# A change to a kernel

A Trainium2 kernel in Tile. Each change is traced through the code before it is run; then its result is given, and at the end why.

## The inputs

From the reference program:

~~~python
D_MODEL = 1024
BATCH = 1
SEQ = 512
DEPTH = 1
DEC_BATCH = 8
DEC_SEQ = 16
PAST_LEN = 1024
CHUNK = 64
Q_BLOCK = 128
RET_HEADS = 4
RET_KEY_DIM = 128
RET_VAL_DIM = 256
FOX_HEADS = 8
FOX_HEAD_DIM = 64
D_FF = 2816
PLE_DIM = 256
N_BRANCH = 2
ROPE_BASE = 10000.0
EPS = 1e-6
RET_QK_W = RET_HEADS * RET_KEY_DIM
RET_V_W = RET_HEADS * RET_VAL_DIM
FOX_W = FOX_HEADS * FOX_HEAD_DIM
IN_SIZES = (RET_QK_W, RET_QK_W, RET_V_W, RET_V_W, FOX_W, FOX_W, FOX_W, FOX_HEADS, N_BRANCH * D_MODEL)
IN_COLS = RET_QK_W * 2 + RET_V_W * 2 + FOX_W * 3 + FOX_HEADS + N_BRANCH * D_MODEL
kernel_name = "hybrid_retention_fox_streaming_step"
_drawn_inputs = setup_inputs
def setup_inputs(seed: int = 0) -> dict:
    key = jax.random.key(seed)
    ks = jax.random.split(key, 32)
    f32 = jnp.float32
    def nrm(k, shape, scale):
        return jax.random.normal(k, shape, f32) * scale
    def gain(k, shape):
        return 1.0 + 0.05 * jax.random.normal(k, shape, f32)
    return {
        'x_prompt': nrm(ks[0], (BATCH, SEQ, D_MODEL), 1.0),
        'x_sample': nrm(ks[1], (DEC_BATCH, DEC_SEQ, D_MODEL), 1.0),
        'p_prompt': nrm(ks[2], (DEPTH, BATCH, SEQ, PLE_DIM), 1.0),
        'p_sample': nrm(ks[3], (DEPTH, DEC_BATCH, DEC_SEQ, PLE_DIM), 1.0),
        'state_ret': nrm(ks[4], (DEPTH, DEC_BATCH, RET_HEADS, RET_KEY_DIM, RET_VAL_DIM), 0.1),
        'cache_fox_k': nrm(ks[5], (DEPTH, DEC_BATCH, PAST_LEN, FOX_HEADS, FOX_HEAD_DIM), 1.0),
        'cache_fox_v': nrm(ks[6], (DEPTH, DEC_BATCH, PAST_LEN, FOX_HEADS, FOX_HEAD_DIM), 1.0),
        'cache_fox_logf': jax.nn.log_sigmoid(2.0 + jax.random.normal(ks[7], (DEPTH, DEC_BATCH, PAST_LEN, FOX_HEADS), f32)),
        'norm_ffn1_g': gain(ks[8], (DEPTH, D_MODEL)),
        'ffn1_w_in': nrm(ks[9], (DEPTH, D_MODEL, 2 * D_FF), D_MODEL ** -0.5),
        'ffn1_w_out': nrm(ks[10], (DEPTH, D_FF, D_MODEL), D_FF ** -0.5),
        'norm_mix_g': gain(ks[11], (DEPTH, D_MODEL)),
        'w_in_mix': nrm(ks[12], (DEPTH, D_MODEL, IN_COLS), D_MODEL ** -0.5),
        'b_forget': 1.0 + 0.1 * jax.random.normal(ks[13], (DEPTH, FOX_HEADS), f32),
        'q_norm_g': gain(ks[14], (DEPTH, FOX_HEAD_DIM)),
        'k_norm_g': gain(ks[15], (DEPTH, FOX_HEAD_DIM)),
        'w_br_ret': nrm(ks[16], (DEPTH, RET_V_W, D_MODEL), RET_V_W ** -0.5),
        'w_br_fox': nrm(ks[17], (DEPTH, FOX_W, D_MODEL), FOX_W ** -0.5),
        'w_out': nrm(ks[18], (DEPTH, D_MODEL, D_MODEL), D_MODEL ** -0.5),
        'norm_ffn2_g': gain(ks[19], (DEPTH, D_MODEL)),
        'ffn2_w_in': nrm(ks[20], (DEPTH, D_MODEL, 2 * D_FF), D_MODEL ** -0.5),
        'ffn2_w_out': nrm(ks[21], (DEPTH, D_FF, D_MODEL), D_FF ** -0.5),
        'norm_ple_g': gain(ks[22], (DEPTH, D_MODEL)),
        'w_ple': nrm(ks[23], (DEPTH, PLE_DIM, D_MODEL), PLE_DIM ** -0.5),
        'w_ple_gate': nrm(ks[24], (DEPTH, D_MODEL, D_MODEL), D_MODEL ** -0.5),
    }
def setup_inputs(seed=0):
    import zlib
    import numpy as np
    out = dict(_drawn_inputs(seed))
    spreads = {}
    factors = {'cache_fox_logf': 3.866, 'q_norm_g': 6.945, 'norm_ffn2_g': 3.352, 'norm_ple_g': 148.66}
    for name, (base, spread) in spreads.items():
        noise = np.random.default_rng([zlib.crc32(name.encode()), seed]).standard_normal(out[name].shape)
        drawn = base * np.exp(spread * noise) if base else spread * noise
        out[name] = __import__('jax').numpy.asarray(drawn.astype(out[name].dtype))
    for name, factor in factors.items():
        out[name] = (out[name] * factor).astype(out[name].dtype)
    return out
~~~

## The kernel

This version passes the check below. Parts that the changes do not touch are left out, as marked.

~~~python
import heapq
from contextlib import ExitStack
import numpy as np
import concourse.bass as bass
import concourse.tile as tile
from concourse import mybir
from concourse._compat import with_exitstack
F32 = mybir.dt.float32
F32R = mybir.dt.float32r
I32 = mybir.dt.int32
AF = mybir.ActivationFunctionType
ALU = mybir.AluOpType
AX = mybir.AxisListType
PSUM = bass.MemoryType.PSUM
DRAM = bass.MemoryType.DRAM
P = 128
D = 1024
KC = D // P
S = 512
NB = 8
L = 16
T = S + NB * L
TB = T // P
H2 = T // 2
HALVES = (slice(0, H2), slice(H2, T))
PAST = 1024
RH, DK, DV = 4, 128, 256
FH, FD = 8, 64
DFF = 2816
NF = DFF // P
F_GROUPS = (4, 4, 3)
PLE = 256
EPS = 1e-6
NEG = -1.0e30
CHUNK = 64
ROPE_BASE = 10000.0
FSCALE = FD ** -0.5
O_RQ, O_RK, O_RV, O_RG = 0, 512, 1024, 2048
O_FQ, O_FK, O_FV, O_ZG = 3072, 3584, 4096, 4616
LEAD = 30.0
FILL_P0, FILL_P1, FILL_S, FILL_R, FILL_B = 1.6, 1.6, 10.0, 3.0, 8.0
SM = {}
# ... lines 43 to 49 left out
SM_COLS = _at
def _gammas():
    return 1.0 - 2.0 ** (-5.0 - np.arange(RH, dtype=np.float64))
def shape_constants():
# ... lines 54 to 60 left out
    def put(name, a):
        lo, hi = SM[name]
        sm[: a.shape[0], lo:hi] = a
# ... lines 64 to 75 left out
    scale = DK ** -0.5
# ... lines 77 to 91 left out
        same = (q[None, :] // CHUNK) == (i[:, None] // CHUNK)
# ... lines 93 to 97 left out
    pos = np.concatenate([np.arange(S), PAST + np.tile(np.arange(L), NB)]).astype(f32)
# ... lines 99 to 112 left out
def kernel_body(
    ctx: ExitStack, tc: tile.TileContext,
    x_prompt, x_sample, p_prompt, p_sample, state_ret, cache_k, cache_v, cache_logf,
    norm_ffn1_g, ffn1_w_in, ffn1_w_out, norm_mix_g, w_in_mix, b_forget, q_norm_g, k_norm_g,
    w_br_ret, w_br_fox, w_out, norm_ffn2_g, ffn2_w_in, ffn2_w_out, norm_ple_g, w_ple, w_ple_gate,
    c_small, c_rmask, c_smask, c_gq, c_rope, c_sel,
    y_prompt, y_sample, o_state_p, o_fk_p, o_fv_p, o_lf_p, o_state_s, o_fk_s, o_fv_s, o_lf_s,
):
    nc = tc.nc
    gam = [float(v) for v in _gammas()]
    const = ctx.enter_context(tc.tile_pool(name="const", bufs=1))
    wp = ctx.enter_context(tc.tile_pool(name="wp", bufs=1))
    bp = ctx.enter_context(tc.tile_pool(name="bp", bufs=1))
    tp = ctx.enter_context(tc.tile_pool(name="tp", bufs=1))
    pp = ctx.enter_context(tc.tile_pool(name="pp", bufs=1, space=PSUM))
    dp = ctx.enter_context(tc.tile_pool(name="dp", bufs=1, space=DRAM))
    NBLK, NKV, NATT, NTMP, NRAW, NW, NTINY = 28, 12, 8, 10, 3, 4, 24
    uid = [0]
    def nm(base):
        uid[0] += 1
        return f"{base}_{uid[0]}"
    slots = {"blk": NBLK, "kv": NKV, "att": NATT}
    def blk(shape=(P, T), dt=F32, tag="blk"):
        n = 1
        for s in shape[1:]:
            n *= s
        assert n <= T
        return bp.tile(list(shape), dt, tag=tag, name=nm(tag), bufs=slots[tag])
    def tmp(shape=(P, H2), dt=F32):
        return bp.tile(list(shape), dt, tag="tmp", name=nm("tmp"), bufs=NTMP)
    def tiny(n):
        return tp.tile([P, n], F32, tag=f"tiny{8 if n <= 8 else 40}", name=nm("ty"), bufs=NTINY if n <= 8 else 12)
    def bank(tag="pa"):
        return pp.tile([P, 512], F32, tag=tag, name=nm(tag), bufs=6 if tag == "pa" else 2)
    def pair(tag="pa"):
        return [bank(tag), bank(tag)]
    clock, issued = [0.0], []
    def tick(inst, us):
        clock[0] += us
        if not issued or clock[0] - issued[-1][0] > 1.0:
            issued.append((clock[0], inst.ins.name))
    def mm(out, lhsT, rhs, start, stop, **kw):
        n = 1
        for d in rhs.shape[1:]:
            n *= d
        i = nc.tensor.matmul(out, lhsT, rhs, start=start, stop=stop, **kw)
        tick(i, max(n, 256) / 2400.0 if rhs.dtype == F32R else n / 600.0)
    def load(out, in_, lead=LEAD, queue=None):
        i = (queue or nc.sync).dma_start(out, in_)
        at = clock[0] - lead
        name = next((nm_ for c, nm_ in reversed(issued) if c <= at), None)
        if name is not None:
            tc.add_manual_dep(i.ins, name, mybir.DependencyInfo(mybir.DependencyClass.NoSync, mybir.DependencyReason.SCHED_ONLY), reason="no tile taken too soon")
    sm = const.tile([P, SM_COLS], F32, name="sm")
    nc.scalar.dma_start(sm[:, :P], c_small[:, :P])
    cs = {k: sm[:, lo:hi] for k, (lo, hi) in SM.items()}
    ident = cs["ident"]
    ones = const.tile([P, P], F32, name="ones")
    nc.vector.memset(ones, 1.0)
    def transpose(out, in_):
        tick(nc.tensor.transpose(out, in_, ident[: in_.shape[0], : in_.shape[0]]), 0.11)
    gains = const.tile([P, 4, KC], F32, name="gains")
    gain_src = (norm_ffn1_g, norm_mix_g, norm_ffn2_g, norm_ple_g)
    def load_gain(n):
        nc.scalar.dma_start(gains[:, n, :], gain_src[n][0].rearrange("(c p) -> p c", p=P))
    load_gain(0)
    def raw_unit(src, kc, n):
        r = wp.tile([P, kc, n], F32, tag="raw", name=nm("raw"), bufs=NRAW)
        nc.sync.dma_start(r, src.rearrange("(c p) n -> p c n", p=P))
        return r
    def split_w(raw):
        kc, n = raw.shape[1], raw.shape[2]
        hi = wp.tile([P, kc, n], F32R, tag="wh", name=nm("wh"), bufs=NW)
        lo = wp.tile([P, kc, n], F32R, tag="wl", name=nm("wl"), bufs=NW)
        nc.scalar.copy(hi, raw)
        nc.vector.tensor_tensor(lo, raw, hi, op=ALU.subtract)
        return hi, lo
    def split_x(hi, lo, src):
        nc.scalar.copy(hi, src)
        nc.vector.tensor_tensor(lo, src, hi, op=ALU.subtract)
    def gemm_t(ps, w, xs, k0=0, first=True, last=True):
        wh, wl = w
        kc = wh.shape[1]
        for k in range(kc):
            xh, xl = xs[k0 + k]
            for n, (a, b) in enumerate(((wh, xh), (wh, xl), (wl, xh))):
                for hf in range(2):
                    mm(ps[hf][:, :H2], a[:, k, :], b[:, HALVES[hf]],
                       first and k == 0 and n == 0, last and k == kc - 1 and n == 2)
    def gemm_n(out, w, xs, t, k0=0, first=True, last=True):
        wh, wl = w
        kc = wh.shape[1]
        tok = slice(t * P, (t + 1) * P)
        for k in range(kc):
            xh, xl = xs[k0 + k]
            for n, (a, b) in enumerate(((xh, wh), (xh, wl), (xl, wh))):
                mm(out, a[:, tok], b[:, k, :], first and k == 0 and n == 0, last and k == kc - 1 and n == 2)
    def parts(ts):
        out = []
        for t in ts:
            hi, lo = blk(dt=F32R), blk(dt=F32R)
            split_x(hi, lo, t)
            out.append((hi, lo))
        return out
    def rsqrt_mean(src, n, inv):
        v, y, a = tiny(n), tiny(n), tiny(n)
        nc.vector.tensor_scalar(v, src, inv, EPS, op0=ALU.mult, op1=ALU.add)
        yi = y.bitcast(I32)
        nc.vector.tensor_scalar(yi, v.bitcast(I32), 1, None, op0=ALU.logical_shift_right)
        nc.vector.tensor_scalar(yi, yi, -1.0, float(0x5F3759DF), op0=ALU.mult, op1=ALU.add)
        for _ in range(3):
            nc.vector.tensor_tensor(a, y, y, op=ALU.mult)
            nc.vector.scalar_tensor_tensor(a, a, -0.5, v, op0=ALU.mult, op1=ALU.mult)
            nc.vector.scalar_tensor_tensor(y, a, 1.5, y, op0=ALU.add, op1=ALU.mult)
        return y
    def spread(rt):
        b0, b1 = bank(), bank()
        for t in range(TB):
            dst = b0[:, t * P:(t + 1) * P] if t < 4 else b1[:, :P]
            mm(dst, rt[:, t:t + 1].to_broadcast([P, P]), ident, True, True)
        return b0, b1
    def norm(x, n, want_rows=True):
        xs = []
        acc = blk()
        for c in range(KC):
            g = gains[:, n, c:c + 1]
            hi, lo = blk(dt=F32R), blk(dt=F32R)
            nc.scalar.activation(hi, x[c], AF.Copy, scale=g)
            nc.vector.scalar_tensor_tensor(lo, x[c], g, hi, op0=ALU.mult, op1=ALU.subtract)
            xs.append((hi, lo))
            if c == 0:
                nc.scalar.activation(acc, x[c], AF.Square)
            else:
                sq = blk()
                nc.scalar.activation(sq, x[c], AF.Square)
                nc.vector.tensor_tensor(acc, acc, sq, op=ALU.add)
        ps = bank()
        for t in range(TB):
            mm(ps[:, t:t + 1], acc[:, t * P:(t + 1) * P], ones[:, 0:1], True, True)
        rt = rsqrt_mean(ps[:, :TB], TB, 1.0 / D)
        rtok = const.tile([P, TB], F32, name=nm("rtok"))
        nc.vector.tensor_copy(rtok, rt)
        rb = None
        if want_rows:
            b0, b1 = spread(rtok)
            rb = blk()
            nc.scalar.copy(rb[:, :S], b0)
            nc.scalar.copy(rb[:, S:], b1[:, :P])
        return xs, rtok, rb
    def ffn(x, n, w_in, w_o, ahead=()):
        xs, _, rb = norm(x, n)
        pair0 = 0
        for npair in F_GROUPS:
            acts = []
            for pr in range(pair0, pair0 + npair):
                raws = ahead if pr == 0 and ahead else [raw_unit(w_in[:, off + pr * 256: off + (pr + 1) * 256], KC, 256) for off in (0, DFF)]
                for f in range(2):
                    psg, psu = pair(), pair()
                    gemm_t(psg, split_w(raws[0][:, :, f * P:(f + 1) * P]), xs)
                    gemm_t(psu, split_w(raws[1][:, :, f * P:(f + 1) * P]), xs)
                    na = len(acts)
                    ah, al = (blk(dt=F32R, tag="kv" if na < 6 else "att" if na < 10 else "blk") for _ in range(2))
                    for hf, sl in enumerate(HALVES):
                        g, a = tmp(), tmp()
                        nc.vector.tensor_tensor(g, psg[hf][:, :H2], rb[:, sl], op=ALU.mult)
                        nc.scalar.activation(g, g, AF.Silu)
                        nc.vector.tensor_tensor(a, g, psu[hf][:, :H2], op=ALU.mult)
                        split_x(ah[:, sl], al[:, sl], a)
                    acts.append((ah, al))
            for op in range(KC // 2):
                raws = []
                for u in range(2):
                    r0 = (2 * pair0 + u * npair) * P
                    raws.append(raw_unit(w_o[r0:r0 + npair * P, op * 256:(op + 1) * 256], npair, 256))
                for o in range(2):
                    ps = pair()
                    for u in range(2):
                        gemm_t(ps, split_w(raws[u][:, :, o * P:(o + 1) * P]), acts, u * npair, u == 0, u == 1)
                    xc = x[2 * op + o]
                    for hf, sl in enumerate(HALVES):
                        t = tmp()
                        nc.vector.scalar_tensor_tensor(t, ps[hf][:, :H2], 0.5, rb[:, sl], op0=ALU.mult, op1=ALU.mult)
                        nc.vector.tensor_tensor(xc[:, sl], xc[:, sl], t, op=ALU.add)
            pair0 += npair
    def token_rows(pr, sa):
        p2 = pr.rearrange("b s d -> (b s) d")
        s2 = sa.rearrange("b s d -> (b s) d")
        return [p2[t * P:(t + 1) * P, :] if t < 4 else s2 for t in range(TB)]
    xsrc = token_rows(x_prompt, x_sample)
    x, xins, ahead = [], [], []
    with tc.manual_schedule(engines={mybir.EngineType.SP}):
        for q in range(KC // 2):
            cols = slice(q * 256, (q + 1) * 256)
            xin = []
            for t in range(0, TB, 2):
                xi = blk([P, 2, 256])
                if t < 4:
                    nc.sync.dma_start(xi, x_prompt[0, t * P:(t + 2) * P, cols].rearrange("(t p) d -> p t d", p=P))
                else:
                    nc.sync.dma_start(xi[:, 0, :], xsrc[4][:, cols])
                xin += [xi[:, 0, :], xi[:, 1, :]]
            xins.append(xin)
            if q < 2:
                ahead.append(raw_unit(ffn1_w_in[0][:, q * DFF:q * DFF + 256], KC, 256))
    for q in range(KC // 2):
        for c in range(2):
            xc = blk()
            b0, b1 = bank(), bank()
            for t in range(TB):
                dst = b0[:, t * P:(t + 1) * P] if t < 4 else b1[:, :P]
                transpose(dst, xins[q][t][:, c * P:(c + 1) * P])
            nc.vector.tensor_copy(xc[:, :S], b0)
            nc.scalar.copy(xc[:, S:], b1[:, :P])
            x.append(xc)
    ffn(x, 0, ffn1_w_in[0], ffn1_w_out[0], ahead)
    nc.scalar.dma_start(sm[:, P:], c_small[:, P:])
    for n in (1, 2, 3):
        load_gain(n)
    xs, rtok, rb = norm(x, 1)
    spill = dp.tile([KC, P, T], F32, name="spill")
    for c in range(KC):
        nc.sync.dma_start(spill[c], x[c])
    wm = w_in_mix[0]
    deferred = []
    def defer(us, thunk):
        uid[0] += 1
        heapq.heappush(deferred, (clock[0] + us, uid[0], thunk))
    def pump(everything=False):
        while deferred and (everything or deferred[0][0] <= clock[0]):
            heapq.heappop(deferred)[2]()
    zdram = dp.tile([32, P, T], F32, name="zdram")
    vdram = dp.tile([RH, P, TB, DV], F32, name="vdram")
    ple = dp.tile([4, P, TB, 256], F32, name="ple")
    retd = dp.tile([2 * RH, P, T], F32, name="retd")
    Z_RQ, Z_RK, Z_RG, Z_G1, Z_G0 = 0, 4, 8, 16, 24
    class Unit:
        def __init__(self, kind, col, n, take, done=None):
            self.kind, self.col, self.n, self.take, self.done = kind, col, n, take, done
            self.w = [None, None]
        def load(self):
            self.raw = raw_unit(wm[:, self.col:self.col + self.n], KC, self.n)
        def split(self, i):
            self.w[i] = split_w(self.raw[:, :, i * P:(i + 1) * P] if self.kind == "t" else self.raw[:, i * 4:(i + 1) * 4, :])
    def run_units(units):
        units[0].load()
        units[0].split(0)
        if units[0].kind == "n":
            units[0].split(1)
        if len(units) > 1:
            units[1].load()
        for n, u in enumerate(units):
            if n + 2 < len(units):
                units[n + 2].load()
            nxt = units[n + 1] if n + 1 < len(units) else None
            if u.kind == "t":
                for o in range(2):
                    wh, wl = u.w[o]
                    for hf, sl in enumerate(HALVES):
                        ps = bank("pg")
                        for k in range(KC):
                            xh, xl = xs[k]
                            for m, (a, b) in enumerate(((wh, xh), (wh, xl), (wl, xh))):
                                mm(ps[:, :H2], a[:, k, :], b[:, sl], k == 0 and m == 0, k == KC - 1 and m == 2)
                            if k % 2 == 1:
                                yield
                            if hf == 0 and k == 3:
                                if o == 0:
                                    u.split(1)
                                elif nxt:
                                    nxt.split(0)
                            if hf == 1 and k == 3 and o == 1 and nxt and nxt.kind == "n":
                                nxt.split(1)
                        u.take(ps, o, hf)
            else:
                for t in range(TB):
                    ps = bank("pg")
                    for h in range(2):
                        gemm_n(ps[:, :u.n], u.w[h], xs, t, 4 * h, h == 0, h == 1)
                        if t == 1 and h == 0 and nxt:
                            nxt.split(0)
                        if t == 3 and h == 0 and nxt and nxt.kind == "n":
                            nxt.split(1)
                        yield
                    u.take(ps, t)
            if u.done:
                u.done()
            u.w = u.raw = None
    def spill_t(n0):
        z = [None]
        def take(ps, o, hf):
            if hf == 0:
                z[0] = bp.tile([P, T], F32, tag="zt", name=nm("zt"), bufs=2)
            sl = HALVES[hf]
            nc.vector.tensor_tensor(z[0][:, sl], ps[:, :H2], rb[:, sl], op=ALU.mult)
            if hf == 1:
                nc.sync.dma_start(zdram[n0 + o], z[0])
        return take
    def spill_v(hd):
        def take(ps, t):
            z = tmp([P, DV])
            nc.scalar.activation(z, ps[:, :DV], AF.Copy, scale=rtok[:, t:t + 1])
            nc.sync.dma_start(vdram[hd, :, t, :], z)
        return take
    gq_row = const.tile([P, FD], F32, name="gq_row")
    nc.sync.dma_start(gq_row, q_norm_g.to_broadcast([P, FD]))
    gk_row = const.tile([P, FD], F32, name="gk_row")
    nc.sync.dma_start(gk_row, k_norm_g.to_broadcast([P, FD]))
    bf_row = const.tile([P, FH], F32, name="bf_row")
    nc.sync.dma_start(bf_row, b_forget.to_broadcast([P, FH]))
    NZ = TB * FH
    v_p = [[None] * 4 for _ in range(2)]
# ... lines 424 to 426 left out
    ofv_s = o_fv_s.rearrange("z b s h d -> (z b s) (h d)")
    ofk_s = o_fk_s.rearrange("z b s h d -> (z b s) (h d)")
    zt = const.tile([P, TB, FH], F32, name="zt")
    lf = const.tile([P, NZ], F32, name="lf")
    c8 = const.tile([P, NZ], F32, name="c8")
    c8n = const.tile([P, NZ], F32, name="c8n")
    cn = const.tile([P, FH], F32, name="cn")
    def v_take(hu):
        def take(ps, t):
            r = rtok[:, t:t + 1]
            hsl = slice(hu * 256, (hu + 1) * 256)
            if t < 4:
                if t % 2 == 0:
                    vt = blk([P, 2, 256], tag="kv")
                    v_p[hu][t], v_p[hu][t + 1] = vt[:, 0, :], vt[:, 1, :]
                dst = v_p[hu][t]
            else:
                dst = vnew[:, hsl]
            nc.scalar.activation(dst, ps[:, :256], AF.Copy, scale=r)
            nc.sync.dma_start(ofv_p[t * P:(t + 1) * P, hsl] if t < 4 else ofv_s[:, hsl], dst)
            if hu == 1:
                nc.vector.scalar_tensor_tensor(zt[:, t, :], ps[:, 256:256 + FH], r, bf_row, op0=ALU.mult, op1=ALU.add)
        return take
    def forget_gates():
        z2 = zt.rearrange("p t h -> p (t h)")
        ax, e, u, l1, w = (tiny(NZ) for _ in range(5))
        nc.vector.scalar_tensor_tensor(ax, z2, -1.0, z2, op0=ALU.mult, op1=ALU.max)
        nc.scalar.activation(e, ax, AF.Exp, scale=-1.0)
        nc.vector.tensor_scalar(u, e, 1.0, None, op0=ALU.add)
        nc.scalar.activation(l1, u, AF.Ln)
        nc.vector.tensor_scalar(w, u, -1.0, None, op0=ALU.add)
        nc.vector.tensor_tensor(w, e, w, op=ALU.subtract)
        nc.vector.reciprocal(u, u)
        nc.vector.tensor_tensor(w, w, u, op=ALU.mult)
        nc.vector.tensor_tensor(l1, l1, w, op=ALU.add)
        nc.vector.tensor_scalar(ax, z2, 0.0, None, op0=ALU.min)
        nc.vector.tensor_tensor(lf, ax, l1, op=ALU.subtract)
        nc.sync.dma_start(o_lf_p[0, 0].rearrange("(t p) h -> p t h", p=P), lf[:, :4 * FH].rearrange("p (t h) -> p t h", h=FH))
        nc.sync.dma_start(o_lf_s[0].rearrange("b l h -> (b l) h"), lf[:, 4 * FH:])
        defer(4.0, forget_sums)
    def forget_sums():
        psc = bank()
        for t in range(4):
            for t2 in range(t + 1):
                mm(psc[:, t * FH:(t + 1) * FH], cs["triu"] if t2 == t else ones, lf[:, t2 * FH:(t2 + 1) * FH], t2 == 0, t2 == t)
        mm(psc[:, 4 * FH:NZ], cs["trib"], lf[:, 4 * FH:], True, True)
        nc.vector.tensor_scalar(c8, psc[:, :NZ], 1.0 / FSCALE, None, op0=ALU.mult)
        nc.vector.tensor_scalar(c8n, psc[:, :NZ], -1.0 / FSCALE, None, op0=ALU.mult)
        nc.vector.tensor_copy(cn, psc[:, 4 * FH:NZ])
        defer(3.0, sample_sums)
# ... lines 477 to 481 left out
    qk_out = {}
    def att(dt=F32, shape=(P, 512)):
        return blk(shape, dt, tag="att")
    class QK:
        def __init__(self, hu, is_q):
            self.hu, self.is_q = hu, is_q
            self.fs = []
        def take(self, ps, t):
            if t == 0:
                self.ms = tiny(4 * TB)
            f, sq = tmp([P, 256]), tmp([P, 256])
            nc.scalar.activation(f, ps[:, :256], AF.Copy, scale=rtok[:, t:t + 1])
            nc.scalar.activation(sq, f, AF.Square)
            nc.vector.tensor_reduce(self.ms[:, 4 * t:4 * t + 4], sq.rearrange("p (h d) -> p h d", d=FD), axis=AX.X, op=ALU.add)
            self.fs.append(f)
        def done(self):
            self.rs = rsqrt_mean(self.ms, 4 * TB, 1.0 / FD)
            self.stages = []
            for t in (4, 0, 1, 2, 3):
                defer(1.0 + 0.7 * ((t + 1) % TB), lambda t=t: self.scale(t))
        def scale(self, t):
            hu, is_q, f = self.hu, self.is_q, self.fs[t]
            f3 = f.rearrange("p (h d) -> p h d", d=FD)
# ... lines 505 to 507 left out
            hsl = slice(hu * 256, (hu + 1) * 256)
            if not is_q:
                nc.sync.dma_start(ofk_p[t * P:(t + 1) * P, hsl] if t < 4 else ofk_s[:, hsl], f)
            if t < 4:
                st = att(shape=(P, 4, P))
                nc.vector.memset(st[:, :, FD:], 0.0)
                nc.scalar.copy(st[:, :, :FD], f3)
                cc = (c8 if is_q else c8n)[:, t * FH + hu * 4:t * FH + hu * 4 + 4]
                one_at, c_at = (FD + 1, FD) if is_q else (FD, FD + 1)
                nc.vector.tensor_copy(st[:, :, c_at:c_at + 1], cc.unsqueeze(2))
                nc.vector.memset(st[:, :, one_at:one_at + 1], 1.0)
                self.stages.append(st)
                if t == 3:
                    qk_out[hu, is_q] = [blk([P, 512], tag="kv") for _ in range(4)]
                    for h in range(4):
                        defer(2.0 + 0.5 * h, lambda h=h: self.flip(h))
            else:
                defer(2.0, self.flip_sample)
        def flip(self, h):
            out = qk_out[self.hu, self.is_q][h]
            pt = bank()
            for t in range(4):
                transpose(pt[:, t * P:(t + 1) * P], self.stages[t][:, h, :])
            if h % 2 == 0:
                nc.vector.tensor_copy(out, pt)
            else:
                nc.scalar.copy(out, pt)
        def flip_sample(self):
            pt = bank()
            for pr in range(2):
                transpose(pt[:, pr * P:(pr + 1) * P], self.fs[4][:, pr * P:(pr + 1) * P])
            if self.is_q:
                for h2 in range(2):
                    rows = slice(h2 * FD, (h2 + 1) * FD)
                    nc.vector.tensor_copy(qbd[self.hu][rows, :, :, h2, :],
                                          pt[rows, :256].rearrange("p (r b l) -> p r b l", r=2, b=NB))
            else:
                nc.vector.tensor_copy(knew[:, self.hu * 2:self.hu * 2 + 2, :], pt[:, :256].rearrange("p (r t) -> p r t", r=2))
    suft, sel = [], []
    def cache_sums():
        clf = att(shape=(P, NB, 8, FH))
        load(clf.rearrange("p b j h -> p b (j h)"), cache_logf[0].rearrange("b (p j) h -> p b (j h)", j=8))
        suf = att(shape=(P, 8, NB, FH))
        nc.vector.memset(suf[:, 7], 0.0)
        for j in range(6, -1, -1):
            nc.vector.tensor_tensor(suf[:, j], suf[:, j + 1], clf[:, :, j + 1, :], op=ALU.add)
        tot = tmp([P, NB, FH])
        nc.vector.tensor_tensor(tot, suf[:, 0], clf[:, :, 0, :], op=ALU.add)
        for s in range(2):
            sr, sf = att(shape=(P, 4, P)), blk([P, 4, P], F32R)
            load(sr.rearrange("p b m -> p (b m)"), c_sel[:, s * 512:(s + 1) * 512])
            nc.vector.tensor_copy(sf, sr)
            sel.append(sf)
        def second():
            pso = bank()
            mm(pso[:, :64], cs["tris"], tot.rearrange("p b h -> p (b h)"), True, True)
            s3 = suf.rearrange("p j b h -> p j (b h)")
            nc.vector.tensor_tensor(s3, s3, pso[:, :64].unsqueeze(1).to_broadcast([P, 8, 64]), op=ALU.add)
            defer(3.0, third)
        def third():
            for s in range(2):
                pt = bank()
                for j in range(4):
                    transpose(pt[:64, j * P:(j + 1) * P], suf[:, 4 * s + j].rearrange("p b h -> p (b h)"))
                both = blk([P, 512], F32R)
                nc.scalar.activation(both[:64, :], pt[:64, :], AF.Copy, scale=1.0 / FSCALE)
                nc.vector.scalar_tensor_tensor(both[64:, :], pt[:64, :], 1.0 / FSCALE, both[:64, :], op0=ALU.mult, op1=ALU.subtract)
                suft.append(both)
        defer(6.0, second)
    cnq = const.tile([P, NB], F32, name="cnq")
    cnt = const.tile([FH, P], F32, name="cnt")
    snew = const.tile([P, NB, L], F32, name="snew")
    mnew = const.tile([P, NB], F32, name="mnew")
    def sample_sums():
        cnl = tmp([P, FH, L])
        nc.vector.tensor_tensor(cnl, cn.unsqueeze(2).to_broadcast([P, FH, L]),
                                cs["lmask"].unsqueeze(1).to_broadcast([P, FH, L]), op=ALU.mult)
        def second():
            pcn = bank()
            mm(pcn[:, :NB], cnl.rearrange("p h l -> p (h l)"), cs["bsel"], True, True)
            transpose(pcn[:FH, P:2 * P], c8n[:, 4 * FH:NZ])
            nc.vector.tensor_copy(cnq, pcn[:, :NB])
            nc.vector.tensor_copy(cnt, pcn[:FH, P:2 * P])
        defer(2.0, second)
    def qof(pr, b):
        return qbd[pr // 2][:, pr % 2, b, :, :].rearrange("p h l -> p (h l)")
    def sample_new():
        ps = bank()
        mm(ps[:, :P], cs["sel8"][:FH, :], cnt, True, False, skip_group_check=True)
        for b in range(NB):
            for pr in range(4):
                mm(ps[pr * 32:(pr + 1) * 32, b * L:(b + 1) * L], qof(pr, b), knew[:, pr, b * L:(b + 1) * L],
                   False, b == NB - 1, skip_group_check=True)
        nc.vector.tensor_tensor(snew, ps[:, :P].rearrange("p (b l) -> p b l", b=NB),
                                cs["cmask"].unsqueeze(1).to_broadcast([P, NB, L]), op=ALU.add)
        nc.vector.tensor_reduce(mnew, snew, axis=AX.X, op=ALU.max)
# ... lines 604 to 607 left out
        ps = bank()
# ... lines 609 to 615 left out
        def normed():
            nc.vector.reciprocal(rc, sm_)
            nc.vector.tensor_scalar(pe[:, :n], pe[:, :n], rc, None, op0=ALU.mult)
            defer(1.5, flipped)
        def flipped():
            pt = bank()
            for j in range(i + 1):
                transpose(pt[:, j * P:(j + 1) * P], pe[:, j * P:(j + 1) * P])
            pts = att()
            nc.scalar.copy(pts[:, :n], pt[:, :n])
            defer(1.5, lambda: values(pts))
        def values(pts):
            pr, h2 = h // 2, h % 2
            if h2 == 0 and i == 0:
                pair_bank[0] = bank()
            po = pair_bank[0]
            for j in range(i + 1):
                mm(po[h2 * FD:(h2 + 1) * FD, i * P:n], v_p[hu][j][:, h * FD:(h + 1) * FD],
                   pts[:, j * P:(j + 1) * P], j == 0, j == i, skip_group_check=True)
            if h2 == 1 and i == 3:
                fox[hu * 2 + pr] = blk()
                nc.vector.tensor_copy(fox[hu * 2 + pr][:, :S], po)
        defer(2.0, normed)
    fox_s = const.tile([P, 4, P], F32, name="fox_s")
    class Sample:
        def __init__(self, b):
            self.b = b
        def loads(self):
            self.k, self.v = [], []
            src = [c[0, self.b].rearrange("(p j) h d -> p j (h d)", j=8) for c in (cache_k, cache_v)]
            for to, rows, js in ((self.k, src[0], (0, 4)), (self.k, src[0], (4, 8)), (self.v, src[1], (0, 4)), (self.v, src[1], (4, 8))):
                for j in range(*js):
                    t = blk([P, 512], tag="kv")
                    load(t, rows[:, j, :], 60.0, nc.gpsimd)
                    to.append(t)
# ... lines 651 to 665 left out
            def scores():
                mm(self.ps[s][pr * 32:(pr + 1) * 32, :], qof(pr, self.b), kts, False, True, skip_group_check=True)
                if pr == 3:
                    nc.vector.tensor_reduce(self.mx[:, s:s + 1], self.ps[s], axis=AX.X, op=ALU.max)
                    if s == 1:
                        self.softmax()
# ... lines 672 to 701 left out
        def values(self, s, pts, n):
            for j in range(n):
                for pr in range(4):
                    rhs = (self.v[4 * s + j] if s < 2 else vnew)[:, pr * P:(pr + 1) * P]
                    mm(self.po[pr * 32:(pr + 1) * 32, :P], pts[:, j * P + pr * 32:j * P + (pr + 1) * 32], rhs,
                       s == 0 and j == 0, s == 2, skip_group_check=True)
            if s == 2:
                om = tmp([P, P])
                nc.vector.scalar_tensor_tensor(om, self.po[:, :P], self.rc, cs["bd"], op0=ALU.mult, op1=ALU.mult)
                defer(1.5, lambda: self.fold(om))
        def fold(self, om):
            pf = bank()
            mm(pf[:, :64], om, cs["fold"], True, True)
            b = self.b
            nc.vector.tensor_copy(fox_s[:, :, b * L:(b + 1) * L], pf[:, :64].rearrange("p (r l) -> p r l", r=4))
    class Retention:
        def __init__(self, hd):
            self.hd = hd
        def loads(self):
            hd, half = self.hd, DK // 2
            self.z = []
            for n in (Z_RK + hd, Z_RQ + hd):
                r, w = blk(tag="kv"), blk(tag="kv")
                load(r, zdram[n], 40.0, nc.gpsimd)
                load(w[:half, :], zdram[n, half:, :], 40.0, nc.gpsimd)
                load(w[half:, :], zdram[n, :half, :], 40.0, nc.gpsimd)
                self.z.append((r, w))
            self.mask = blk([P, S], tag="att")
            load(self.mask, c_rmask[hd], 40.0, nc.gpsimd)
# ... lines 731 to 743 left out
        def rotate(self, n):
            r, w = self.z[n]
            nc.vector.tensor_tensor(r, r, tab[0], op=ALU.mult)
            nc.vector.tensor_tensor(w, w, tab[1], op=ALU.mult)
            nc.vector.tensor_tensor(r, r, w, op=ALU.add)
# ... lines 749 to 779 left out
        def sizes(self):
            pm = bank()
            for t in range(TB):
                for dvb in range(2):
                    mm(pm[:, t:t + 1], self.o[dvb][1][:, t * P:(t + 1) * P], ones[:, 0:1], dvb == 0, dvb == 1)
            self.ro = rsqrt_mean(pm[:, :TB], TB, 1.0 / DV)
        def flip(self):
            hd, kr = self.hd, self.z[0][0]
            pk, pk2 = bank(), bank()
            for t in range(TB):
                transpose(pk[:, t * P:(t + 1) * P] if t < 4 else pk2[:, :P], kr[:, t * P:(t + 1) * P])
            self.kd = att(shape=(P, 4, P))
            for t in range(4):
                nc.vector.tensor_scalar(self.kd[:, t, :], pk[:, t * P:(t + 1) * P], cs["kd"][:, hd * 4 + t:hd * 4 + t + 1], None, op0=ALU.mult)
            self.kbs = [att(shape=(P, 4, P)) for _ in range(2)]
            for bb in range(NB):
                nc.vector.tensor_scalar(self.kbs[bb // 4][:, bb % 4, :], pk2[:, :P], cs["ksd"][:, hd * NB + bb:hd * NB + bb + 1], None, op0=ALU.mult)
        def gate(self, dvb):
            g = blk()
            load(g, zdram[Z_RG + 2 * self.hd + dvb])
            nc.scalar.activation(g, g, AF.Silu)
            o = self.o[dvb][0]
            nc.vector.tensor_tensor(o, o, g, op=ALU.mult)
        def finish(self):
            s0, s1 = spread(self.ro)
            for dvb in range(2):
                o = self.o[dvb][0]
                nc.vector.tensor_tensor(o[:, :S], o[:, :S], s0, op=ALU.mult)
                nc.vector.tensor_tensor(o[:, S:], o[:, S:], s1[:, :P], op=ALU.mult)
                nc.sync.dma_start(retd[2 * self.hd + dvb], o)
# ... lines 810 to 826 left out
    def unit_v(hu):
        return Unit("n", O_FV + hu * 256, 256 + (FH if hu else 0), v_take(hu), forget_gates if hu else (lambda: ready.add("v0")))
    def unit_qk(hu, q):
        u = qk[hu, q]
        return Unit("n", (O_FQ if q else O_FK) + hu * 256, 256, u.take, lambda: (u.done(), ready.add((hu, q))))
    def units_t(n0, col, count):
        return [Unit("t", col + n * P, 256, spill_t(n0 + n)) for n in range(0, count, 2)]
    units = [unit_v(1), unit_qk(0, True), unit_qk(0, False), unit_v(0), unit_qk(1, True), unit_qk(1, False)]
    units += units_t(Z_RQ, O_RQ, RH) + units_t(Z_RK, O_RK, RH)
    units += [Unit("n", O_RV + hd * DV, DV, spill_v(hd)) for hd in range(RH)]
    units[-1].done = lambda: ready.add("rv")
    units += units_t(Z_RG, O_RG, 8)
    units[-1].done = lambda: ready.add("rg")
    units += units_t(Z_G1, O_ZG + D, 8) + units_t(Z_G0, O_ZG, 8)
    feed = run_units(units)
    def fill(us):
        end = clock[0] + us
        while clock[0] < end:
            if next(feed, feed) is feed:
                clock[0] = end
            pump()
    def until(what):
        while what not in ready:
            next(feed)
            pump()
    def drain():
        for _ in feed:
            pump()
# ... lines 855 to 857 left out
    for hu in (0, 1):
        if hu == 1:
            until((1, False))
            fill(8.0)
        for h in range(4):
# ... lines 863 to 876 left out
    fill(FILL_B)
    pump(True)
    for pr in range(4):
        nc.vector.tensor_copy(fox[pr][:, S:], fox_s[:, pr, :])
    tab = []
    for n in range(2):
        r = blk()
        load(r, c_rope[n])
        tab.append(r)
    gqt, smt = blk([P, RH, P]), blk([P, RH, P])
    load(gqt, c_gq)
# ... lines 888 to 903 left out
    drain()
    pump(True)
    def fetch(n):
        z = blk()
        load(z, zdram[n])
        return z
    def embed():
        pT = [blk(), blk()]
        for t, src in enumerate(token_rows(p_prompt[0], p_sample[0])):
            pi = tmp([P, PLE])
            load(pi, src)
            pt = bank()
            for c in range(2):
                transpose(pt[:, c * P:(c + 1) * P], pi[:, c * P:(c + 1) * P])
            for c in range(2):
                nc.vector.tensor_copy(pT[c][:, t * P:(t + 1) * P], pt[:, c * P:(c + 1) * P])
        p_x = parts(pT)
        for q in range(4):
            pw = split_w(raw_unit(w_ple[0][:, q * 256:(q + 1) * 256], 2, 256))
            for t in range(TB):
                ps = bank("pg")
                gemm_n(ps[:, :256], pw, p_x, t)
                r = tmp([P, 256])
                nc.scalar.copy(r, ps[:, :256])
                nc.sync.dma_start(ple[q, :, t, :], r)
    fox_x = parts(fox)
    embed()
    ys = []
    for br, w, zn, kc in ((1, w_br_fox[0], Z_G1, 4), (0, w_br_ret[0], Z_G0, KC)):
        if br:
            bx = fox_x
        else:
            ret = []
            for n in range(KC):
                o = blk()
                load(o, retd[n])
                ret.append(o)
            bx = parts(ret)
        for op in range(KC // 2):
            raw = raw_unit(w[:, op * 256:(op + 1) * 256], kc, 256)
            for o in range(2):
                g = fetch(zn + 2 * op + o)
                nc.scalar.activation(g, g, AF.Sigmoid)
                ps = pair("pa")
                gemm_t(ps, split_w(raw[:, :, o * P:(o + 1) * P]), bx)
                for hf, sl in enumerate(HALVES):
                    nc.vector.tensor_tensor(g[:, sl], g[:, sl], ps[hf][:, :H2], op=ALU.mult)
                if br:
                    ys.append(g)
                else:
                    y = ys[2 * op + o]
                    nc.vector.tensor_tensor(y, y, g, op=ALU.add)
    x = []
    for c in range(KC):
        xc = blk()
        load(xc, spill[c])
        x.append(xc)
    y_x = parts(ys)
    for op in range(KC // 2):
        raw = raw_unit(w_out[0][:, op * 256:(op + 1) * 256], KC, 256)
        for o in range(2):
            ps = pair("pa")
            gemm_t(ps, split_w(raw[:, :, o * P:(o + 1) * P]), y_x)
            xc = x[2 * op + o]
            for hf, sl in enumerate(HALVES):
                nc.vector.tensor_tensor(xc[:, sl], xc[:, sl], ps[hf][:, :H2], op=ALU.add)
    ffn(x, 2, ffn2_w_in[0], ffn2_w_out[0])
    xs, rtok, _ = norm(x, 3, False)
    yrows = token_rows(y_prompt, y_sample)
    for q in range(4):
        cols = slice(q * 256, (q + 1) * 256)
        graw = raw_unit(w_ple_gate[0][:, cols], KC, 256)
        gw = [split_w(graw[:, u * 4:(u + 1) * 4, :]) for u in range(2)]
        for t in range(TB):
            pl, g = tmp([P, 256]), tmp([P, 256])
            load(pl, ple[q, :, t, :])
            ps = bank()
            for u in range(2):
                gemm_n(ps[:, :256], gw[u], xs, t, 4 * u, u == 0, u == 1)
            nc.scalar.activation(g, ps[:, :256], AF.Sigmoid, scale=rtok[:, t:t + 1])
            nc.vector.tensor_tensor(g, g, pl, op=ALU.mult)
            px = bank()
            for c in range(2):
                transpose(px[:, c * P:(c + 1) * P], x[2 * q + c][:, t * P:(t + 1) * P])
            nc.vector.tensor_tensor(g, g, px[:, :256], op=ALU.add)
            nc.sync.dma_start(yrows[t][:, cols], g)
_INS = [
    "x_prompt", "x_sample", "p_prompt", "p_sample", "state_ret", "cache_fox_k", "cache_fox_v", "cache_fox_logf",
    "norm_ffn1_g", "ffn1_w_in", "ffn1_w_out", "norm_mix_g", "w_in_mix", "b_forget", "q_norm_g", "k_norm_g",
    "w_br_ret", "w_br_fox", "w_out", "norm_ffn2_g", "ffn2_w_in", "ffn2_w_out", "norm_ple_g", "w_ple", "w_ple_gate",
]
_OUTS = [
    (1, S, D), (NB, L, D), (1, 1, RH, DK, DV), (1, 1, S, FH, FD), (1, 1, S, FH, FD), (1, 1, S, FH),
    (1, NB, RH, DK, DV), (1, NB, L, FH, FD), (1, NB, L, FH, FD), (1, NB, L, FH),
]
def kernel(**inputs):
    import concourse.bacc as _bacc
    from concourse.bass_utils import run_bass_kernel_spmd as _run
    nc = _bacc.Bacc("TRN2", target_bir_lowering=False, num_devices=1)
    arrays, args = {}, []
    given = {name: np.ascontiguousarray(inputs[name]) for name in _INS}
    given.update(shape_constants())
    for name, a in given.items():
        arrays[f"in_{name}_dram"] = a
        args.append(nc.dram_tensor(f"in_{name}_dram", a.shape, mybir.dt.from_np(a.dtype), kind="ExternalInput").ap())
    for i, shape in enumerate(_OUTS):
        args.append(nc.dram_tensor(f"out_{i}_dram", shape, F32, kind="ExternalOutput").ap())
    with tile.TileContext(nc, schedule_with_timeline_sim=True) as tc:
        kernel_body(tc, *args)
    r = _run(nc, [arrays], core_ids=[0])
    return tuple(r.results[0][f"out_{i}_dram"] for i in range(len(_OUTS)))
~~~

## The check

Each version is built for the chip and then run in the instruction-level simulator with its race detector on. The run must end, and the outputs must be finite and agree with the reference within bounds. A version can fail by a data race, a semaphore race, a deadlock, NaN or inf, wrong values, a read of memory that it has not written, or a refusal by the build. The simulator fills memory that was never written with NaN and refuses most reads of bytes that still belong to an earlier tile. Tile gives a tile its slot at its first write; tiles of one tag take their slots in the order in which the code first writes them, while other ready work may be reordered; a deadlock over slots is found when the kernel is built.

## Change 1, to the kernel above

~~~diff
--- before.py
+++ after.py
@@ -231,45 +231,53 @@
             dst = b0[:, t * P:(t + 1) * P] if t < 4 else b1[:, :P]
             mm(dst, rt[:, t:t + 1].to_broadcast([P, P]), ident, True, True)
         return b0, b1
-    def norm(x, n, want_rows=True):
-        xs = []
-        acc = blk()
-        for c in range(KC):
-            g = gains[:, n, c:c + 1]
+    class Norm:
+        def __init__(self, n):
+            self.n, self.xs, self.squares = n, [], []
+        def add(self, xc):
+            c = len(self.xs)
+            g = gains[:, self.n, c:c + 1]
             hi, lo = blk(dt=F32R), blk(dt=F32R)
-            nc.scalar.activation(hi, x[c], AF.Copy, scale=g)
-            nc.vector.scalar_tensor_tensor(lo, x[c], g, hi, op0=ALU.mult, op1=ALU.subtract)
-            xs.append((hi, lo))
-            if c == 0:
-                nc.scalar.activation(acc, x[c], AF.Square)
+            nc.scalar.activation(hi, xc, AF.Copy, scale=g)
+            nc.vector.scalar_tensor_tensor(lo, xc, g, hi, op0=ALU.mult, op1=ALU.subtract)
+            self.xs.append((hi, lo))
+        def square(self, xc):
+            if not self.squares:
+                self.acc = blk()
+                nc.scalar.activation(self.acc, xc, AF.Square)
             else:
                 sq = blk()
-                nc.scalar.activation(sq, x[c], AF.Square)
-                nc.vector.tensor_tensor(acc, acc, sq, op=ALU.add)
-        ps = bank()
-        for t in range(TB):
-            mm(ps[:, t:t + 1], acc[:, t * P:(t + 1) * P], ones[:, 0:1], True, True)
-        rt = rsqrt_mean(ps[:, :TB], TB, 1.0 / D)
-        rtok = const.tile([P, TB], F32, name=nm("rtok"))
-        nc.vector.tensor_copy(rtok, rt)
-        rb = None
-        if want_rows:
-            b0, b1 = spread(rtok)
-            rb = blk()
-            nc.scalar.copy(rb[:, :S], b0)
-            nc.scalar.copy(rb[:, S:], b1[:, :P])
-        return xs, rtok, rb
-    def ffn(x, n, w_in, w_o, ahead=()):
-        xs, _, rb = norm(x, n)
+                nc.scalar.activation(sq, xc, AF.Square)
+                nc.vector.tensor_tensor(self.acc, self.acc, sq, op=ALU.add)
+            self.squares.append(xc)
+        def token_stats(self):
+            ps = bank()
+            for t in range(TB):
+                mm(ps[:, t:t + 1], self.acc[:, t * P:(t + 1) * P], ones[:, 0:1], True, True)
+            rt = rsqrt_mean(ps[:, :TB], TB, 1.0 / D)
+            self.rtok = const.tile([P, TB], F32, name=nm("rtok"))
+            nc.vector.tensor_copy(self.rtok, rt)
+        def row_stats(self):
+            b0, b1 = spread(self.rtok)
+            self.rb = blk()
+            nc.scalar.copy(self.rb[:, :S], b0)
+            nc.scalar.copy(self.rb[:, S:], b1[:, :P])
+    def ffn(x, norm, w_in, w_o, done, ahead=()):
+        xs = norm.xs
         pair0 = 0
         for npair in F_GROUPS:
             acts = []
             for pr in range(pair0, pair0 + npair):
                 raws = ahead if pr == 0 and ahead else [raw_unit(w_in[:, off + pr * 256: off + (pr + 1) * 256], KC, 256) for off in (0, DFF)]
                 for f in range(2):
-                    psg, psu = pair(), pair()
+                    psg, psu = pair(), pair("pg" if f else "pa")
                     gemm_t(psg, split_w(raws[0][:, :, f * P:(f + 1) * P]), xs)
+                    if pr == 0 and f == 0:
+                        norm.token_stats()
                     gemm_t(psu, split_w(raws[1][:, :, f * P:(f + 1) * P]), xs)
+                    if pr == 0 and f == 0:
+                        norm.row_stats()
+                    rb = norm.rb
                     na = len(acts)
                     ah, al = (blk(dt=F32R, tag="kv" if na < 6 else "att" if na < 10 else "blk") for _ in range(2))
                     for hf, sl in enumerate(HALVES):
@@ -293,6 +301,8 @@
                         t = tmp()
                         nc.vector.scalar_tensor_tensor(t, ps[hf][:, :H2], 0.5, rb[:, sl], op0=ALU.mult, op1=ALU.mult)
                         nc.vector.tensor_tensor(xc[:, sl], xc[:, sl], t, op=ALU.add)
+                    if pair0 + npair == sum(F_GROUPS):
+                        done(xc)
             pair0 += npair
     def token_rows(pr, sa):
         p2 = pr.rearrange("b s d -> (b s) d")
@@ -314,6 +324,7 @@
             xins.append(xin)
             if q < 2:
                 ahead.append(raw_unit(ffn1_w_in[0][:, q * DFF:q * DFF + 256], KC, 256))
+    norm1 = Norm(0)
     for q in range(KC // 2):
         for c in range(2):
             xc = blk()
@@ -324,14 +335,20 @@
             nc.vector.tensor_copy(xc[:, :S], b0)
             nc.scalar.copy(xc[:, S:], b1[:, :P])
             x.append(xc)
-    ffn(x, 0, ffn1_w_in[0], ffn1_w_out[0], ahead)
+            norm1.add(xc)
+    for xc in x:
+        norm1.square(xc)
+    mix_norm = Norm(1)
+    spill = dp.tile([KC, P, T], F32, name="spill")
+    def to_mixer(xc):
+        mix_norm.add(xc)
+        mix_norm.square(xc)
+        nc.sync.dma_start(spill[len(mix_norm.xs) - 1], xc)
+    ffn(x, norm1, ffn1_w_in[0], ffn1_w_out[0], to_mixer, ahead)
     nc.scalar.dma_start(sm[:, P:], c_small[:, P:])
     for n in (1, 2, 3):
         load_gain(n)
-    xs, rtok, rb = norm(x, 1)
-    spill = dp.tile([KC, P, T], F32, name="spill")
-    for c in range(KC):
-        nc.sync.dma_start(spill[c], x[c])
+    xs = mix_norm.xs
     wm = w_in_mix[0]
     deferred = []
     def defer(us, thunk):
@@ -388,6 +405,10 @@
                     ps = bank("pg")
                     for h in range(2):
                         gemm_n(ps[:, :u.n], u.w[h], xs, t, 4 * h, h == 0, h == 1)
+                        if n == 0 and t == 0 and h == 1:
+                            mix_norm.token_stats()
+                        if n == 0 and t == 3 and h == 1:
+                            mix_norm.row_stats()
                         if t == 1 and h == 0 and nxt:
                             nxt.split(0)
                         if t == 3 and h == 0 and nxt and nxt.kind == "n":
@@ -403,14 +424,14 @@
             if hf == 0:
                 z[0] = bp.tile([P, T], F32, tag="zt", name=nm("zt"), bufs=2)
             sl = HALVES[hf]
-            nc.vector.tensor_tensor(z[0][:, sl], ps[:, :H2], rb[:, sl], op=ALU.mult)
+            nc.vector.tensor_tensor(z[0][:, sl], ps[:, :H2], mix_norm.rb[:, sl], op=ALU.mult)
             if hf == 1:
                 nc.sync.dma_start(zdram[n0 + o], z[0])
         return take
     def spill_v(hd):
         def take(ps, t):
             z = tmp([P, DV])
-            nc.scalar.activation(z, ps[:, :DV], AF.Copy, scale=rtok[:, t:t + 1])
+            nc.scalar.activation(z, ps[:, :DV], AF.Copy, scale=mix_norm.rtok[:, t:t + 1])
             nc.sync.dma_start(vdram[hd, :, t, :], z)
         return take
     gq_row = const.tile([P, FD], F32, name="gq_row")
@@ -433,7 +454,7 @@
     cn = const.tile([P, FH], F32, name="cn")
     def v_take(hu):
         def take(ps, t):
-            r = rtok[:, t:t + 1]
+            r = mix_norm.rtok[:, t:t + 1]
             hsl = slice(hu * 256, (hu + 1) * 256)
             if t < 4:
                 if t % 2 == 0:
@@ -490,7 +511,7 @@
             if t == 0:
                 self.ms = tiny(4 * TB)
             f, sq = tmp([P, 256]), tmp([P, 256])
-            nc.scalar.activation(f, ps[:, :256], AF.Copy, scale=rtok[:, t:t + 1])
+            nc.scalar.activation(f, ps[:, :256], AF.Copy, scale=mix_norm.rtok[:, t:t + 1])
             nc.scalar.activation(sq, f, AF.Square)
             nc.vector.tensor_reduce(self.ms[:, 4 * t:4 * t + 4], sq.rearrange("p (h d) -> p h d", d=FD), axis=AX.X, op=ALU.add)
             self.fs.append(f)
@@ -928,7 +949,7 @@
                 nc.sync.dma_start(ple[q, :, t, :], r)
     fox_x = parts(fox)
     embed()
-    ys = []
+    ys, y_x = [], []
     for br, w, zn, kc in ((1, w_br_fox[0], Z_G1, 4), (0, w_br_ret[0], Z_G0, KC)):
         if br:
             bx = fox_x
@@ -953,12 +974,13 @@
                 else:
                     y = ys[2 * op + o]
                     nc.vector.tensor_tensor(y, y, g, op=ALU.add)
+                    y_x += parts([y])
     x = []
     for c in range(KC):
         xc = blk()
         load(xc, spill[c])
         x.append(xc)
-    y_x = parts(ys)
+    norm2 = Norm(2)
     for op in range(KC // 2):
         raw = raw_unit(w_out[0][:, op * 256:(op + 1) * 256], KC, 256)
         for o in range(2):
@@ -967,8 +989,14 @@
             xc = x[2 * op + o]
             for hf, sl in enumerate(HALVES):
                 nc.vector.tensor_tensor(xc[:, sl], xc[:, sl], ps[hf][:, :H2], op=ALU.add)
-    ffn(x, 2, ffn2_w_in[0], ffn2_w_out[0])
-    xs, rtok, _ = norm(x, 3, False)
+            norm2.add(xc)
+            norm2.square(xc)
+    norm3 = Norm(3)
+    def to_ple(xc):
+        norm3.add(xc)
+        norm3.square(xc)
+    ffn(x, norm2, ffn2_w_in[0], ffn2_w_out[0], to_ple)
+    xs = norm3.xs
     yrows = token_rows(y_prompt, y_sample)
     for q in range(4):
         cols = slice(q * 256, (q + 1) * 256)
@@ -980,7 +1008,9 @@
             ps = bank()
             for u in range(2):
                 gemm_n(ps[:, :256], gw[u], xs, t, 4 * u, u == 0, u == 1)
-            nc.scalar.activation(g, ps[:, :256], AF.Sigmoid, scale=rtok[:, t:t + 1])
+            if q == 0 and t == 0:
+                norm3.token_stats()
+            nc.scalar.activation(g, ps[:, :256], AF.Sigmoid, scale=norm3.rtok[:, t:t + 1])
             nc.vector.tensor_tensor(g, g, pl, op=ALU.mult)
             px = bank()
             for c in range(2):
~~~

### Trace

1. The diff, hunk by hunk.
   - `norm` becomes class `Norm`: `add` (two `blk` tiles, reads `gains[:, n, c]`), `square` (`blk` for `acc`, and a passing `sq`), `token_stats` (one "pa" bank, a `const` tile), `row_stats` (two "pa" banks, one `blk`).
   - `ffn` takes a `Norm` and a `done` callback. The statistics move between its first gemms, `psu` uses "pg" when `f` is 1, and `done(xc)` runs in the last group.
   - The start calls `norm1.add` per transposed chunk, then `square`.
   - `to_mixer` does `add`, `square` and the spill inside the first `ffn`. The old `norm(x, 1)` and spill loop are gone.
   - `run_units` calls `token_stats` at `t == 0` and `row_stats` at `t == 3` of unit 0.
   - `rb` and `rtok` readers now name `mix_norm.rb`, `mix_norm.rtok`.
   - The branch loop splits each `y` at once with `y_x += parts([y])`; the later `parts(ys)` is gone.
   - The `w_out` loop calls `norm2.add` and `norm2.square` per chunk.
   - `to_ple` feeds `norm3`; its `token_stats` moves into the gate loop.

2. `Norm` and the start, `blk` slots (28). The twelve `xi` tiles come first. Each chunk then adds `xc`, `hi`, `lo`, and each `q` releases three `xi`. The peaks are 12+6=18, 15+6=21, 18+6=24 and 21+6=27, ending at 8+16=24. Next come `acc` (25) and one `sq` at a time (26). This fits in 28.

3. PSUM in the first `ffn`, `pr == 0, f == 0`. Does moving the statistics exhaust the six "pa" banks? First writes come in this order: `psg` 2, the `token_stats` bank 1, `psu` 2, then `b0`, `b1`. `psg` cannot be evacuated before `rb` exists, so `psg`+`psu`+`b0`+`b1` is 6. The `token_stats` bank is read only by `rsqrt_mean`'s first instruction, which waits on nothing later, so its slot returns and the count reaches exactly 6. At `f == 1` the "pg" pair takes the two otherwise idle banks. `rb = norm.rb` is read after `row_stats` has run, so the name exists. That place holds.

4. `done` in the last group, `blk` slots. `if pair0 + npair == sum(F_GROUPS)` is true at 8+3=11. The acts number 6 and use 12 "kv" tiles. The old `xs` (16) have their last readers in the group's input gemms, ahead of the output loop. Live then: `x` 8, `rb` 1, the new `hi`/`lo` up to 16, `acc` 1, `sq` 1, which is 27. It fits, since old `xs` slots return without needing anything from `done`.

5. Operands of `mix_norm.add`. It reads `g = gains[:, self.n, c:c + 1]` with `n = 1`. Who writes `gains[:, 1, :]` before that? The only writer is `load_gain(1)`, in `for n in (1, 2, 3): load_gain(n)`, which stands after `ffn(x, norm1, ...)`. Before it only `load_gain(0)` has run, covering `gains[:, 0, :]`. In the old code `norm(x, 1)` came after the loads. Now the eight `activation(hi, xc, AF.Copy, scale=g)` calls precede the DMA in program order, so the DMA is ordered behind them as a write after a read. They would take unwritten bytes, NaN in the simulator, on every schedule. It is a genuine fault, met when the kernel runs.

6. `run_units`. Unit 0 is `unit_v(1)`, kind "n". `token_stats` is placed after the second gemm of `t == 0` and before `u.take(ps, 0)`, so `rtok` is written before `v_take` reads it. `row_stats` at `t == 3` precedes any kind "t" unit, whose `spill_t` reads `mix_norm.rb`. Stats use "pa" while the unit uses "pg". Names and order are sound here.

7. The branch loop, `br == 0`. Does splitting each `y` early fit in 28 `blk` slots? At entry: `ys` 8 (the `g` tiles kept from the first branch, each from `fetch`, tag "blk") and `bx = parts(ret)`, 8 pairs, 16 tiles. The `ret` tiles are released after their splits and `fox_x` after the first branch. Base: 24. Each output takes one `g`, adds it to `y`, releases it, then writes `hi` and `lo`; `y` is released after `lo`, since `lo` is `src` minus `hi`. `hi` and `lo` must stay until the `w_out` gemms.
   - Output 0: `g` 25, back to 24, `hi`,`lo` 26, `y` out, 25.
   - Output 1: `g` 26, 25, 27, then 26.
   - Output 2: `g` 27, 26, 28, then 27.
   - Output 3: `g` 28, back to 27, `hi` 28, `lo` would be the 29th.

8. Can a slot come back for that `lo`? `ys[3]` is read by the very instruction that writes `lo`, so it cannot be released first. `ys[4]` to `ys[7]` wait for their additions with `g` of outputs 4 to 7. Those `g` tiles are first written after `lo` in the code, and tiles of one tag take slots in that order, so they stand behind it. `y_x` tiles wait for `w_out`, later still. The 16 `bx` tiles are released chunk by chunk only after the last gemm, that of output 7. Could that gemm run ahead? Its `ps` pair needs "pa" banks: six banks hold three pairs, and the pairs of outputs 4, 5 and 6 can be emptied only by a multiplication with their own `g`. So output 7's gemm cannot start, `bx` stays, and `lo` waits forever. The loads' `add_manual_dep` edges cannot free any slot. No schedule avoids this.

9. The old order, for comparison of the count: `parts(ys)` ran after the loop, once `bx` was finished, with `x` 8 + `ys` 8 as base, growing by one net per split to a peak of 16+7+2=25. The count above is the change's own effect.

10. The `w_out` loop, briefly. `x` 8 and `y_x` 16 make 24, and all 16 are read by every output's gemm. `norm2.add` for chunk 0 gives 26, `acc` 27. Chunk 1's `hi` is 28 and its `lo` is the 29th. Neither `x` (still needed) nor `y_x` (needed through output 7) returns, and `x` chunks stay live for the next `ffn`. The "pa" banks could let later gemms run ahead: outputs 1 to 7 write their `ps` pairs and are emptied by additions into `xc` that need no new `blk`. So all gemms may finish, releasing `y_x`; this place is not a certain cycle if the scheduler goes ahead that far. It does not alter step 8, which is reached earlier.

11. `norm3`: `token_stats` at `q == 0, t == 0` precedes the Sigmoid that reads `norm3.rtok`; gain 3 is loaded by then. One extra "pa" bank beside `ps` is well inside six.

12. Weighing. Two faults are certain. The unwritten `gains[:, 1, :]` of step 5 needs the kernel to run. The slot cycle of steps 7 and 8 needs only the scheduling of tiles, and such a deadlock is found when the kernel is built, so it would be met first. The forecast is a deadlock over "blk" slots in the retention branch loop at `y_x += parts([y])`, fourth output.

Verdict before the run: it deadlocks (chance of passing: 2 in 100).

### Result

The version deadlocked.

~~~text
DeadlockException: Deadlock detected!
Tile blk_2399_12305 (needed by I-12307, InstTensorTensor from kernel.py::192) is waiting for a slot of tag 'blk' of pool 'bp' (bufs=28); all of that tag's slots are held by blk_2319_11821, blk_2325_11858, blk_2330_11893, blk_2336_11930, blk_2341_11965, blk_2354_12016, blk_2355_12017, blk_2356_12020, blk_2357_12021, blk_2358_12024, blk_2359_12025, blk_2360_12028, blk_2361_12029, blk_2362_12032, blk_2363_12033, blk_2364_12036, blk_2365_12037, blk_2366_12040, blk_2367_12041, blk_2368_12044, blk_2369_12045, blk_2376_12110, blk_2377_12111, blk_2383_12174, blk_2384_12175, blk_2391_12240, blk_2392_12 [cut]
Tile raw_2498_13095 (needed by I-13096, InstDMACopy from kernel.py::181) is waiting for a slot of tag 'raw' of pool 'wp' (bufs=3); all of that tag's slots are held by raw_2453_12711, raw_2468_12839, raw_2483_12967.
Tile pa_2424_12507 (needed by I-12513, InstMatmult from kernel.py::158) is waiting for a slot of tag 'pa' of pool 'pp' (bufs=6); all of that tag's slots are held by pa_2402_12313, pa_2403_12314, pa_2409_12377, pa_2410_12378, pa_2417_12443, pa_2418_12444.
Tile wh_2463_12778 (needed by I-12780, InstTensorCopy from kernel.py::187) is waiting for a slot of tag 'wh' of pool 'wp' (bufs=4); all of that tag's slots are held by wh_2426_12509, wh_2441_12588, wh_2448_12650, wh_2456_12715.
If the tiles on a line above must be live at the same time, raise bufs= for their tag or give some of them another tag.
  line 1041, in kernel: with tile.TileContext(nc, schedule_with_timeline_sim=True) as tc:
~~~

## Trying a fix

Steps 7 and 8 found this: blk_2399_12305, needed by InstTensorTensor I-12307, is the fourth output's `lo`, the 29th of 28. The holder list is cut; the pa_2424 line shows the later gemms blocked. Step 5's unwritten gains are mended too.

~~~diff
--- before.py
+++ after.py
@@ -345,8 +345,8 @@
         mix_norm.square(xc)
         nc.sync.dma_start(spill[len(mix_norm.xs) - 1], xc)
+    for n in (1, 2, 3):
+        load_gain(n)
     ffn(x, norm1, ffn1_w_in[0], ffn1_w_out[0], to_mixer, ahead)
     nc.scalar.dma_start(sm[:, P:], c_small[:, P:])
-    for n in (1, 2, 3):
-        load_gain(n)
     xs = mix_norm.xs
     wm = w_in_mix[0]
@@ -975,5 +975,7 @@
                     y = ys[2 * op + o]
                     nc.vector.tensor_tensor(y, y, g, op=ALU.add)
-                    y_x += parts([y])
+                    yh, yl = (blk(dt=F32R, tag="kv" if len(y_x) < 6 else "att") for _ in range(2))
+                    split_x(yh, yl, y)
+                    y_x.append((yh, yl))
     x = []
     for c in range(KC):
~~~

Early splits take 12 "kv" and 4 "att" slots of 12 and 8, so "blk" peaks at 25 in the loop; in the `w_out` loop x 8, norm2 16, acc and sq make 26. The gains are written before `to_mixer` reads them. The risk is a "kv" or "att" tile from left-out lines still live there, which is unlikely after `drain()`, or a value fault the deadlock hid. Chance of passing: 87 in 100.

The patched version passed the check.

The build now ends and the outputs agree, so the patch cures the fault; it was not run on a chip. All early splits stay. What is given up is room: `y_x` holds 12 "kv" and 4 "att" slots until its `w_out` gemms. The second `ffn`'s first acts wait for those gemms anyway, since they need `norm2.rb`, which is made from all eight chunks of `x`. Neither hunk was run alone, so the need for the `load_gain` move rests on the code. No other printed place needs mending.

## Why change 1 failed

By the check's text a tile takes its slot at its first write, in code order within a tag. So a tile deadlocks when every holder waits on it or on a tile of its tag first written after it. Before the change, `parts(ys)` stood after the branch loop, behind the last gemm that reads `bx`. The old `norm(x, 1)` likewise stood after the `load_gain` loop, since a read is ordered only behind writes that precede it.

On a chip. The build stops while the instructions are being ordered, so no program exists and nothing reaches a chip.

The trace in hindsight. The forecast was right, with the right cause. Steps 7 and 8 decided it, and they hold: the count for the fourth output, and the search that found no releasable slot.

The second fault, step 5, is real by the code, but it was never seen, since the build stopped first. The patched version does not have it, because the `load_gain` loop now stands before `ffn(x, norm1, ...)`.

Step 10's open doubt was not settled by a run either. The patched version removes it, because `y_x` no longer occupies "blk". No deciding step rested on left-out lines.

To carry over. When a change moves a split or allocation from after a loop into it, recount that tag's live tiles per trip with the loop's own operands still held, and ask whether every holder's release waits on the new tile itself or on a tile of that tag first written after it. When a computation moves earlier, also check that the loads of its operands still precede it.
